# A change to a kernel

A Trainium2 kernel in Tile. Each change is traced through the code before it is run; then its result is given, and at the end why.

## The inputs

From the reference program:

~~~python
D_MODEL = 1024
BATCH = 1
SEQ = 1024
DEPTH = 1
GLA_HEADS = 4
GLA_DK = 64
GLA_DV = 128
GLA_KEY_W = GLA_HEADS * GLA_DK
GLA_VAL_W = GLA_HEADS * GLA_DV
GLA_GATE_RANK = 16
GLA_GATE_NORMALIZER = 16.0
GLA_CHUNK = 64
POOL_GROUPS = 4
POOL_WINDOWS = (2, 4, 8, 16)
POOL_W = D_MODEL // 2
POOL_GW = POOL_W // POOL_GROUPS
IN_WIDTHS = (GLA_KEY_W, GLA_KEY_W, GLA_VAL_W, GLA_VAL_W, GLA_GATE_RANK, POOL_W, D_MODEL, D_MODEL)
D_IN = sum(IN_WIDTHS)
N_GROUPS = 4
EXPERTS_PER_GROUP = 8
N_EXPERTS = N_GROUPS * EXPERTS_PER_GROUP
TOP_K_IN_GROUP = 2
D_EXPERT = 256
MOE_BLOCK = 128
NORM_EPS = 1e-6
MIX_WIDTH = D_MODEL
CONV_WIDTH = MIX_WIDTH // 2
ATTN_HEADS = 8
HEAD_DIM = (MIX_WIDTH - CONV_WIDTH) // ATTN_HEADS
ATTN_WIDTH = ATTN_HEADS * HEAD_DIM
CONV_K = 3
DILATED_CONFIGS = ((128, 1), (512, 4), (2048, 16))
Q_BLOCK = 128
NUM_BUCKETS = 32
MAX_DISTANCE = 1024
EPS = 1e-6
NEG = -1e30
_drawn_inputs = setup_inputs
def setup_inputs(seed=0):
    out = dict(first_inputs(seed))
    for name, value in second_inputs(seed + 1).items():
        if name != "x":
            out[name + "_2"] = value
    return out
def setup_inputs(seed=0):
    import zlib
    import numpy as np
    out = dict(_drawn_inputs(seed))
    spreads = {}
    factors = {'b_router_group': 7.763,
     'b_router_expert': 3.416,
     'conv_b_2': 8.0,
     'q_norm_w_2': 8.0,
     'k_norm_w_2': 8.0,
     'rel_bias_2': 3.091}
    for name, (base, spread) in spreads.items():
        noise = np.random.default_rng([zlib.crc32(name.encode()), seed]).standard_normal(out[name].shape)
        drawn = base * np.exp(spread * noise) if base else spread * noise
        out[name] = __import__('jax').numpy.asarray(drawn.astype(out[name].dtype))
    for name, factor in factors.items():
        out[name] = (out[name] * factor).astype(out[name].dtype)
    return out
~~~

## The kernel

This version passes the check below. Parts that the changes do not touch are left out, as marked.

~~~python
import heapq
import math
from contextlib import ExitStack
import numpy as np
import concourse.bass as bass
import concourse.tile as tile
from concourse import mybir
from concourse.masks import make_identity
from concourse._compat import with_exitstack
F32 = mybir.dt.float32
F32R = mybir.dt.float32r
BF16 = mybir.dt.bfloat16
I32 = mybir.dt.int32
AF = mybir.ActivationFunctionType
OP = mybir.AluOpType
AX = mybir.AxisListType
P = 128
T = 1024
D = 1024
NT = T // P
KC = D // P
EPS = 1e-6
BIG = 1e30
NE = 32
NOB = 21
CAP = 96
QD = 5
D1, D2, D3, D4, D5, D6 = 1, 2, 2, 1, 1, 1
LASTB = 5
NX = 1
AHEAD, FA, KEEP = 5, 3, 2
DILS = (1, 4, 16)
SKEW = 384
NBUCKET = 32
RSQRT_MAGIC = 0x5F3759DF
class Later:
    def __init__(self):
        self.now = 0
        self.n = 0
        self.queue = []
    def at(self, delay, fn):
        heapq.heappush(self.queue, (self.now + delay, self.n, fn))
        self.n += 1
    def step(self, n=1):
        for _ in range(n):
# ... lines 46 to 52 left out
def first_then_second_block(ctx: ExitStack, tc: tile.TileContext, a: dict, out: bass.AP):
    nc = tc.nc
    V, A, G, PE, SY = nc.vector, nc.scalar, nc.gpsimd, nc.tensor, nc.sync
    late = Later()
    C = ctx.enter_context(tc.tile_pool(name="const", bufs=1))
    S = ctx.enter_context(tc.tile_pool(name="small", bufs=2))
    B = ctx.enter_context(tc.tile_pool(name="blocks", bufs=1))
    PS = ctx.enter_context(tc.tile_pool(name="psum", bufs=8, space=bass.MemoryType.PSUM))
# ... lines 61 to 68 left out
    NBLK, NWR, NWH, NEW, NRB = 26, 4, 3, 0, 19
    def blk(name, shape=(P, 2, 512), dtype=F32):
        return B.tile(list(shape), dtype, name=name, tag="blk", bufs=NBLK)
    def psum(shape, name="ps"):
        t = PS.tile([P, 512], F32, name=name, tag="ps")
        n = int(np.prod(shape[1:]))
        v = t[: shape[0], :n]
        if len(shape) == 3:
            v = v.rearrange("p (a b) -> p a b", a=shape[1])
        elif len(shape) == 4:
            v = v.rearrange("p (a b c) -> p a b c", a=shape[1], b=shape[2])
        return v
    def rsqrt(x, n):
        y = S.tile([P, n], F32, name="rsq_y", tag=f"rsy{n}", bufs=6)
        u = S.tile([P, n], F32, name="rsq_u", tag=f"rsu{n}", bufs=3)
        V.tensor_scalar(y.bitcast(I32), x.bitcast(I32), 1, None, op0=OP.logical_shift_right)
        V.tensor_scalar(y.bitcast(I32), y.bitcast(I32), -1, RSQRT_MAGIC, op0=OP.mult, op1=OP.add)
        for _ in range(3):
            V.scalar_tensor_tensor(u, y, -0.5, y, op0=OP.mult, op1=OP.mult)
            V.tensor_mul(u, u, x)
            V.scalar_tensor_tensor(y, u, 1.5, y, op0=OP.add, op1=OP.mult)
        return y
    def mean_rstd(ss, n, width):
        V.tensor_scalar(ss, ss, 1.0 / width, EPS, op0=OP.mult, op1=OP.add)
        return rsqrt(ss, n)
    def raw_w(src, k, n, tag="wr"):
        raw = B.tile([P, k, n], F32, name="wr", tag=tag, bufs=NWR if tag == "wr" else NBLK)
# ... lines 96 to 102 left out
    def split(hi, lo, src, scale=None):
        if scale is None:
            both = A.copy(hi, src), V.tensor_sub(lo, src, hi.bitcast(F32))
        else:
            both = (A.activation(hi, src, AF.Copy, scale=scale),
                    V.scalar_tensor_tensor(lo, src, scale, hi.bitcast(F32), op0=OP.mult, op1=OP.subtract))
        return [i.ins for i in both]
    def split_w(src, k, n, tag="wr", keep=False):
        raw = raw_w(src, k, n, tag)
        hi, lo = split_tiles(k, n, keep)
# ... lines 113 to 118 left out
    def pair(w, c0, kc=KC, later=False):
        raws = [raw_w(w[k0 * P:(k0 + 4) * P, c0:c0 + 256].rearrange("(k p) n -> p k n", p=P), 4, 256)
                for k0 in range(0, kc, 4)]
        def make(m):
            if kc == 4:
                hl = B.tile([P, 2, 4, P], F32R, name="wb", tag="wb", bufs=4)
                hi, lo = hl[:, 0], hl[:, 1]
            else:
                hi, lo = split_tiles(kc, P)
# ... lines 128 to 132 left out
        PE.matmul(ps, lhs[0], rhs[0], start=start, stop=False)
        PE.matmul(ps, lhs[0], rhs[1], start=False, stop=False)
        PE.matmul(ps, lhs[1], rhs[0], start=False, stop=stop)
    def cols_first(w, xT, emit, kc=KC, blocks=None):
        ps = psum((P, 512))
# ... lines 138 to 146 left out
    def low_rank(xT, emit, blocks=None):
        ps = psum((P, 512))
        for k in range(2 if blocks else 0):
            blocks(k)
        for k in range(KC):
            if blocks and k + 2 < KC:
                blocks(k + 2)
            hi, lo = xT.parts[k][:, 0, :], xT.parts[k][:, 1, :]
# ... lines 155 to 180 left out
    halves = [slice(0, 512), slice(512, 1024)]
    class Acts:
        def __init__(self, label):
            self.parts = [blk(f"{label}{k}", dtype=F32R) for k in range(KC)]
            self.r = self.rb = None
# ... lines 186 to 200 left out
        def take(self, dst, ps, scale=1.0):
# ... lines 202 to 218 left out
    raws, n_raw, extra, loads = {}, [0], [], []
    w_experts = (a["w_exp_gate"][0], a["w_exp_up"][0], a["w_exp_down"][0])
    def load_expert(e, after=None):
# ... lines 222 to 228 left out
        for src in srcs:
# ... lines 230 to 233 left out
            raw = pool.tile([P, src.shape[1], src.shape[2]], F32, name="ew", tag=tag, bufs=bufs)
# ... lines 235 to 242 left out
    R = experts.enter_context(tc.tile_pool(name="routing", bufs=1))
    first = ExitStack()
    W = first.enter_context(tc.tile_pool(name="first", bufs=1))
    ident = C.tile([P, P], F32, name="ident")
# ... lines 247 to 259 left out
    def col_scales(cs):
        part = S.tile([P, 4, 4], F32, name="ss16", tag="ss16", bufs=2)
        for c, xc in enumerate(cs):
            sq = blk("sq", (P, 4, 256))
            for i in range(4):
                A.activation(sq[:, i], xc[:, i], AF.Square, accum_out=part[:, i, c:c + 1])
        ss = S.tile([P, 4], F32, name="ss4", tag="ss4", bufs=2)
        V.tensor_reduce(ss, part, axis=AX.X, op=OP.add)
# ... lines 268 to 276 left out
    def row_scales(xs):
        ss = S.tile([P, 4], F32, name="ss4", tag="ss4", bufs=2)
        for i, xt in enumerate(xs):
            sq = blk("sq", (P, D))
            A.activation(sq, xt, AF.Square, accum_out=ss[:, i:i + 1])
        return mean_rstd(ss, 4, D)
    def normed(xs):
        r = row_scales(xs)
        for i, xt in enumerate(xs):
            V.tensor_scalar(xt, xt, r[:, i:i + 1], None, op0=OP.mult)
        return xs
    def turned_rows(parts, n, name, queue):
# ... lines 289 to 297 left out
        def turn():
            ps = psum((P, n))
            PE.transpose(ps, gr, ident[:n, :n])
            t = C.tile([P, n], F32, name=name)
            V.tensor_copy(t, ps)
            return t
        return turn
# ... lines 305 to 307 left out
    def load_low():
        raw = W.tile([P, KC, 16], F32, name="w_low_raw")
        SY.dma_start(raw, w_in[:, 1536:1552].rearrange("(k p) n -> p k n", p=P))
        split(w_low[:, :, :16], w_low[:, :, 16:], raw)
# ... lines 312 to 317 left out
    G.memset(tri, 1.0)
    G.affine_select(out=tri, in_=tri, compare_op=OP.is_ge, fill=0.0, base=0, pattern=[[1, P]], channel_multiplier=-1)
    le_mask = W.tile([P, P], I32, name="le_mask")
    V.tensor_copy(le_mask, tri)
    before = C.tile([P, P], BF16, name="before")
    V.tensor_sub(before, tri, ident)
# ... lines 324 to 326 left out
    V.tensor_scalar(tri16[:, :P], tri, 1.0 / 16, None, op0=OP.mult)
    V.tensor_scalar(tri16[:64, :P], tri16[:64, :P], -1.0 / 16, None, op0=OP.add)
# ... lines 329 to 331 left out
    G.iota(iota_s, pattern=[[1, P]], base=0, channel_multiplier=0, allow_small_or_imprecise_dtypes=True)
    rank8 = C.tile([P, 8], F32, name="rank8")
    V.tensor_scalar(rank8, iota_s[:, :8], -1.0, 8.0, op0=OP.mult, op1=OP.add)
    pcol = C.tile([P, 1], F32, name="pcol")
    G.iota(pcol, pattern=[[1, 1]], base=0, channel_multiplier=1, allow_small_or_imprecise_dtypes=True)
    cnt = W.tile([P, 4, 16], F32, name="cnt")
    for g, wd in enumerate((2, 4, 8, 16)):
        V.tensor_scalar(cnt[:, g, :], iota_s[:, :16], 1.0, float(wd), op0=OP.add, op1=OP.min)
    V.reciprocal(cnt, cnt)
    wa = W.tile([P, 256], F32R, name="wa")
    def load_alpha():
        raw = blk("wa_raw", (P, 256))
        V.memset(raw[96:], 0.0)
        for c in range(0, 96, 16):
            SY.dma_start(raw[c:c + 16, :], a["w_alpha_up"].rearrange("o r n -> (o r) n"))
        for c in (96, 97):
            SY.dma_start(raw[c:c + 1, :], a["b_alpha"])
        def parts():
            low = blk("wa_low", (P, 256))
            V.tensor_copy(wa, raw)
            V.tensor_sub(low, raw, wa.bitcast(F32))
            V.tensor_copy(wa[64:96], low[64:96])
            V.tensor_scalar(wa[96:], raw[96:], ident[96:, 96:97], None, op0=OP.mult)
            V.scalar_tensor_tensor(wa[96:], low[96:], ident[96:, 97:98], wa[96:].bitcast(F32), op0=OP.mult, op1=OP.add)
        return parts
    split_alpha = load_alpha()
    wr = R.tile([P, KC, 72], F32R, name="w_router")
    fold = R.tile([72, 36], F32, name="fold")
    G.memset(fold, 0.0)
    for base in (0, -36):
        G.affine_select(out=fold, in_=fold, compare_op=OP.not_equal, fill=1.0, base=base, pattern=[[-1, 36]],
                        channel_multiplier=1)
    br = R.tile([P, 36], F32, name="b_router")
    g2 = R.tile([P, D], F32, name="g2")
# ... lines 366 to 376 stand in the diff
        SY.dma_start(br[:, 4:], a["b_router_expert"].rearrange("o g e -> o (g e)").to_broadcast([P, 32]))
    strip_d = tc.dram_tile([8, 3, SKEW], F32, name="strip")
    skew_d = tc.dram_tile([P, 8 * 3 * SKEW], F32, name="skew")
    rb = C.tile([NBUCKET + 1, 8], F32, name="rel_bias")
    def bias_strips():
        V.memset(rb, 1.0)
        SY.dma_start(rb[:NBUCKET, :], a["rel_bias_2"])
        V.tensor_scalar(rb[:NBUCKET, :], rb[:NBUCKET, :], -1.0, None, op0=OP.mult)
        pick = blk("pick", (NBUCKET + 1, 2, SKEW)), blk("pick", (NBUCKET + 1, 2, SKEW))
        SY.dma_start(pick[0], a["bucket_rows"][:, :2, :])
        SY.dma_start(pick[1][:, 0, :], a["bucket_rows"][:, 2, :])
        def strips():
            for c in range(3):
                ps = psum((8, SKEW))
                PE.matmul(ps, rb, pick[c // 2][:, c % 2, :], start=True, stop=True)
                st = blk("strip_sb", (8, SKEW))
                V.tensor_copy(st, ps)
                SY.dma_start(strip_d[:, c, :], st)
            SY.dma_start(skew_d, strip_d.rearrange("h c s -> (h c s)").rearrange("(o n) -> o n", o=1)
                         .to_broadcast([P, 8 * 3 * SKEW]))
        late.at(STRIPS, strips)
    x_acc = tc.dram_tile([T, D], F32, name="x_acc")
    h2_d = tc.dram_tile([T, D], F32, name="h2_rows")
    wgt = C.tile([P, 3, NT, 2], BF16, name="wgt")
    posk = C.tile([P, NT, 2], F32, name="posk")
    oh = C.tile([P, NT, 2, NE], BF16, name="oh")
    asg = C.tile([P, NT, NE], BF16, name="asg")
    row_idx = C.tile([P, NE], I32, name="row_idx")
    y_d = tc.dram_tile([2 * T, D], F32, name="y_rows")
    row_wgt = C.tile([P, NE], F32, name="row_wgt")
# ... lines 407 to 409 left out
    rows = [("norm_w", a["norm_w_2"].rearrange("(k p) -> k p", p=P)),
# ... lines 411 to 417 left out
    at = {}
    nrow = 0
    for name, src in rows:
        at[name] = nrow
        nrow += src.shape[0]
    turn_gains = turned_rows([src for _, src in rows], nrow, "gains", G)
    gains = []
    def gain(name, k, n=1):
        if not gains:
            gains.append(turn_gains())
        return gains[0][:, at[name] + k:at[name] + k + n]
    sT = [W.tile([P, 2, 2, P], F32, name=f"sT{i}") for i in range(2)]
    for t in sT:
        G.memset(t, 0.0)
    carry = W.tile([P, 2, P], F32, name="carry")
# ... lines 433 to 491 stand in the diff
        e = R.tile(shape, F32, name="fe", tag=f"fe{n}", bufs=2)
        top = R.tile([P, 4], F32, name="top", tag="top", bufs=4)
        V.tensor_reduce(top, x, axis=AX.X, op=OP.max)
        V.tensor_tensor(e, x, top[:, :, None].to_broadcast(shape), op=OP.is_equal)
        V.tensor_mul(e, e, rank8[:, None, :n].to_broadcast(shape))
        V.tensor_reduce(m, e, axis=AX.X, op=OP.max)
        V.tensor_tensor(onehot, e, m[:, :, None].to_broadcast(shape), op=OP.is_equal)
        return top
    def small(name, shape, dtype=F32):
        return R.tile([P] + list(shape), dtype, name=name, tag=name, bufs=1)
    def route_half(hf):
        ts = slice(4 * hf, 4 * hf + 4)
        lg = lgs[hf]
        gl = lg[:, :, :4]
        ohg = small("ohg", (4, 4))
        gm = first_max(gl, 4, ohg)
        eg = small("eg", (4, 4))
        V.tensor_sub(eg, gl, gm[:, :, None].to_broadcast([P, 4, 4]))
        A.activation(eg, eg, AF.Exp)
        gp = small("gp", (4,))
        V.tensor_reduce(gp, eg, axis=AX.X, op=OP.add)
        V.reciprocal(gp, gp)
        le = small("le", (4, 4, 8))
        V.tensor_mul(le, lg[:, :, 4:].rearrange("p t (g e) -> p t g e", g=4),
                     ohg[:, :, :, None].to_broadcast([P, 4, 4, 8]))
        el = small("el", (4, 8))
        V.tensor_reduce(el, le.rearrange("p t g e -> p t e g"), axis=AX.X, op=OP.add)
        o1, o2 = small("o1", (4, 8)), small("o2", (4, 8))
        e1 = first_max(el, 8, o1)
        V.scalar_tensor_tensor(el, o1, -BIG, el, op0=OP.mult, op1=OP.add)
        e2 = first_max(el, 8, o2)
        for k, o in enumerate((o1, o2)):
            V.tensor_mul(oh[:, ts, k, :].rearrange("p t (g e) -> p t g e", g=4),
                         ohg[:, :, :, None].to_broadcast([P, 4, 4, 8]),
                         o[:, :, None, :].to_broadcast([P, 4, 4, 8]))
        V.tensor_add(asg[:, ts, :], oh[:, ts, 0, :], oh[:, ts, 1, :])
        val = blk("val", (P, 4, 2, 6, NE), BF16)
        A.activation(val[:, :, :, 0, :], oh[:, ts], AF.Copy, scale=pcol)
# ... lines 530 to 536 stand in the diff
        pp = psum((P, 4, NE))
        for i in range(4):
            t = 4 * hf + i
            for tt in range(t):
                PE.matmul(pp[:, i, :], onesb, asg[:, tt, :], start=tt == 0, stop=False)
            PE.matmul(pp[:, i, :], before, asg[:, t, :], start=t == 0, stop=True)
        ex = small("ex", (4,))
        V.tensor_sub(ex, e2, e1)
        A.activation(ex, ex, AF.Exp)
        pr = small("pr", (4, 2, NE))
        V.tensor_mul(pr, oh[:, ts], pp[:, :, None, :].to_broadcast([P, 4, 2, NE]))
        V.tensor_reduce(posk[:, ts, :], pr, axis=AX.X, op=OP.add)
        sels = []
        for i in range(2):
            sel = R.tile([P, 4, P], BF16, name="sel", tag="sel", bufs=2)
# ... lines 552 to 554 left out
            sels.append(sel)
        den = small("den", (4,))
        V.tensor_scalar(den, ex, 1.0, None, op0=OP.add)
        V.reciprocal(den, den)
        w2 = small("w2", (4, 2))
        V.tensor_mul(w2[:, :, 0], gp, den)
        V.tensor_mul(w2[:, :, 1], w2[:, :, 0], ex)
        rest = small("rest", (4, 2))
        V.tensor_copy(wgt[:, 0, ts, :], w2)
# ... lines 564 to 594 stand in the diff
        V.memset(aT[96:].bitcast(F32), 1.0)
        def parts_of(low):
            V.tensor_copy(aT[:32], low[:32])
            V.tensor_sub(aT[32:64], low[:32], aT[:32].bitcast(F32))
            V.tensor_copy(aT[64:96], aT[:32].bitcast(F32))
        def emit_a(ps):
            def scaled():
                h.owe(r0[0])
                low = W.tile([P, 512], F32, name="low", tag="tmp", bufs=4)
                V.tensor_mul(low[:32, :], ps[:32, :], h.rb[:32, :])
                parts_of(low)
            if hf == 0:
                late.at(2 * OWE, scaled)
            else:
                parts_of(ps)
        def turn(k):
            ins = h.block(turn_part, gain1[:, k:k + 1], k)
            if k <= LASTB:
                newest[:] = ins
        low_rank(h, emit_a, None if hf else turn)
# ... lines 615 to 619 left out
        if hf == 1:
            zero = blk("zero", (P, D))
            G.memset(zero, 0.0)
            for i in range(8):
                r0_ = T * (i // 4) + P * (i % 4)
                late.at(2 * i, lambda r0_=r0_: SY.dma_start(y_d[r0_:r0_ + P], zero))
        if hf == 0:
            split_alpha()
            r0.append(col_scales(xc0))
            pw_raw = raw_w(a["pool_w"].rearrange("o g c d -> c (o g) d"), 4, P)
            split(pw[:, 0], pw[:, 1], pw_raw)
        la = blk("la", (P, 4, 256))
        def decay_logs():
            ea = blk("ea", (P, 4, 256))
            for c in (0, 2):
                ps = psum((P, 2, 256))
                for i in range(2):
                    PE.matmul(ps[:, i, :], aT[:, (c + i) * P:(c + i + 1) * P], wa, start=True, stop=True)
                V.tensor_scalar(la[:, c:c + 2, :], ps, 0.0, None, op0=OP.min)
                A.activation(ea[:, c:c + 2, :], ps, AF.Abs)
            A.activation(ea, ea, AF.Exp, scale=-1.0)
            A.activation(ea, ea, AF.Ln, bias=ones, scale=1.0)
            V.tensor_sub(la, la, ea)
        late.at(1 if hf else 2 * OWE, decay_logs)
        qT, kT = blk("qT"), blk("kT")
        for j in range(4):
            def emit_qk(ps, j=j):
                dst, scale = (qT[:, j, :], 0.125) if j < 2 else (kT[:, j - 2, :], 1.0)
                if h.rb is None and hf == 0:
                    late.at(2 * OWE - 2 - 2 * j, lambda: h.take(dst, ps, scale))
                else:
                    h.take(dst, ps, scale)
# ... lines 652 to 659 left out
        def decays():
            for c in range(4):
                ps = psum((P, 2, P + 1))
                for hp in range(2):
                    PE.matmul(ps[:, hp, :], la[:, c, hp * P:(hp + 1) * P], tri16, start=True, stop=True)
                V.tensor_copy(bmid[:, c, :], ps[:, :, P])
                V.tensor_copy(bend[:, c, :], ps[:, :, P - 1])
                for dst, src, sc in ((qd, qT, 1.0), (kd, kT, -1.0)):
                    A.activation(dst[:, c], ps[:, :, :P], AF.Exp, scale=sc)
# ... lines 669 to 675 left out
        late.at(4, decays)
# ... lines 677 to 680 left out
        def scores(c):
            ps = [psum((P, 2, P)) for _ in range(2)]
# ... lines 683 to 694 left out
        def outputs(c):
# ... lines 696 to 721 left out
            sq = W.tile([P, 4, P], F32, name="osq", tag="tmp", bufs=4)
            V.tensor_mul(sq, ov, ov)
            ss = W.tile([P, 4], F32, name="oss", tag="oss", bufs=2)
# ... lines 725 to 728 left out
        def pool(g, w):
# ... lines 730 to 736 left out
            while step < wd:
# ... lines 738 to 741 left out
            V.scalar_tensor_tensor(df, src[:, 16:], 1.0 / wd, up[:, 16:], op0=OP.mult, op1=OP.subtract)
# ... lines 743 to 746 left out
            split(dhl[:, 0, :], dhl[:, 1, :], df)
            mx = blk(f"mix{g}", dtype=F32R)
            mix.append(mx)
            def mixed():
                ps = psum((P, 512))
                mm3(ps, (pw[:, 0, g, :], pw[:, 1, g, :]), (dhl[:, 0, :], dhl[:, 1, :]), True, True)
                split(mx[:, 0, :], mx[:, 1, :], ps, gain("pool_s", g))
            late.at(3, mixed)
# ... lines 755 to 771 left out
        for c in range(4):
            fillers.pop(0)()
# ... lines 774 to 779 left out
        def gated(j):
            pt = psum((P, 512))
            for i in range(4):
                PE.transpose(pt[:, i * P:(i + 1) * P], on[i // 2][:, i % 2, j * P:(j + 1) * P], ident)
            t = W.tile([P, 512], F32, name="ogt", tag="tmp", bufs=4)
            V.scalar_tensor_tensor(t, pt, gain("gla_g", j), rsil[j // 2][:, j % 2, :], op0=OP.mult, op1=OP.mult)
            split(og[j][:, 0, :], og[j][:, 1, :], t)
        for j in range(4):
            late.at(1, lambda j=j: gated(j))
# ... lines 789 to 791 left out
        for jj in range(4):
# ... lines 793 to 795 left out
            for m in range(2):
                j = 2 * jj + m
                sg = [W.tile([P, 512], F32, name="sg", tag="tmp", bufs=4) for _ in range(2)]
# ... lines 799 to 803 left out
                split(mT[j][:, 0, :], mT[j][:, 1, :], sg[0])
        x1 = load_x(hf)
        if hf == 0:
            xn1 = normed(load_x(1))
            hT[1] = Acts("h1_")
            for k in range(KC):
                late.at(7 + k, lambda k=k: hT[1].block(xn1, gain1[:, k:k + 1], k))
        if hf == 1:
            first.close()
            extra.append(experts.enter_context(tc.tile_pool(name="extra", bufs=1)))
            return last_rows(mT, x1)
        for q in range(2):
            def emit(ps, i):
                dst = x1[i][:, halves[q]]
                V.tensor_add(dst, dst, ps)
# ... lines 819 to 825 stand in the diff
            for i in range(4):
                sl = slice(i * P, (i + 1) * P)
                for k in (k0, k0 + 1):
                    mm3(tiles[i], (mT[k][:, 0, sl], mT[k][:, 1, sl]), w(k), k == 0, k == KC - 1)
            late.step(2)
        for i in range(4):
            dst = x1[i][:, halves[0]]
            V.tensor_add(dst, dst, tiles[i])
        w = wide(w_out, 512, keep=KEEP)
        for i in range(4):
            sl = slice(i * P, (i + 1) * P)
            ps = psum((P, 512))
            for k in range(KC):
                mm3(ps, (mT[k][:, 0, sl], mT[k][:, 1, sl]), w(k), k == 0, k == KC - 1)
                if k == KC // 2 - 1:
# ... lines 841 to 850 stand in the diff
    half(1)
# ... lines 852 to 864 stand in the diff
                                    bounds_check=T - 1, oob_is_err=False).ins
    def put_rows(src, place, n):
        G.indirect_dma_start(out=y_d, out_offset=bass.IndirectOffsetOnAxis(ap=place[:n], axis=0),
                             in_=src[:n], in_offset=None, bounds_check=2 * T - 1, oob_is_err=False)
    xT, gu, act, aT, yp = {}, {}, {}, {}, {}
    def fetch(e):
        return gather_rows(xg[e % (FA + 1)], row_idx[:, e:e + 1], CAP)
    def turn_rows(e):
        xv = xg[e % (FA + 1)].rearrange("p (c k) -> p k c", k=KC)
        hi, lo = [E.tile([P, KC, CAP], F32R, name="xh", tag="xh", bufs=4) for _ in range(2)]
        for q in range(2):
            ps = psum((P, 4, CAP))
            for i in range(4):
                PE.transpose(ps[:, i, :], xv[:CAP, 4 * q + i, :], ident[:CAP, :CAP])
            split(hi[:, 4 * q:4 * q + 4, :], lo[:, 4 * q:4 * q + 4, :], ps)
        xT[e] = hi, lo
    n_split = [0]
    def expert_tiles(k, n):
# ... lines 883 to 885 left out
        return [E.tile([P, k, n], F32R, name="ehl", tag="ehl", bufs=2 * NX) for _ in range(2)]
    def into(e, i):
# ... lines 888 to 890 left out
        for q in range(2):
            hi, lo = expert_tiles(4, 256)
            split(hi, lo, raws[e][2 * i + q])
            for kk in range(4):
                k = 4 * q + kk
                mm3(gu[e][:, i, :], (xh[:, k, :], xl[:, k, :]), (hi[:, kk, :], lo[:, kk, :]), k == 0, k == KC - 1)
        if i == 0:
            act[e] = E.tile([P, 256], F32, name="act", tag="act", bufs=2)
# ... lines 899 to 901 left out
    def turn_act(e):
        av = act[e].rearrange("p (c k) -> p k c", k=2)
        ps = psum((P, 2, CAP))
        for k in range(2):
            PE.transpose(ps[:, k, :], av[:CAP, k, :], ident[:CAP, :CAP])
        aT[e] = [E.tile([P, 2, CAP], F32R, name="ah", tag="ah", bufs=4) for _ in range(2)]
        split(aT[e][0], aT[e][1], ps)
    def down(e):
        ah, al = aT[e]
        yps = [psum((CAP, 512)) for _ in range(2)]
        for k in range(2):
            hi, lo = expert_tiles(2, 512)
            split(hi, lo, raws[e][4 + k])
            for n in range(2):
                mm3(yps[n], (ah[:, k, :], al[:, k, :]), (hi[:, n, :], lo[:, n, :]), k == 0, k == 1)
        yt = blk("yt", (P, D))
        for n in range(2):
            A.activation(yt[:CAP, halves[n]], yps[n], AF.Copy, scale=row_wgt[:CAP, e:e + 1])
        if e < NE - 1:
            put_rows(yt, row_place[:, e:e + 1], CAP)
        else:
            yhl = [blk("yhl", (P, D), F32R) for _ in range(2)]
            for n in range(2):
                split(yhl[0][:CAP, halves[n]], yhl[1][:CAP, halves[n]], yt[:CAP, halves[n]])
            last_y.extend([yt] + yhl)
    last_y = []
    last_place = E.tile([P, 1], I32, name="last_place")
    picks = []
    def place_last():
        at = E.tile([P, 5], F32, name="last_at")
        picks.append(blk("picks", (P, 512), F32R))
        V.tensor_copy(last_place, row_place[:, NE - 1:NE])
        V.tensor_copy(at[:, 4:], row_idx[:, NE - 1:NE])
        for i in range(4):
            V.tensor_scalar(at[:, i:i + 1], at[:, 4:], float(-P * i), None, op0=OP.add)
            V.tensor_scalar(picks[0][:, i * P:(i + 1) * P], iota_s, at[:, i:i + 1], None, op0=OP.is_equal)
    def add_last(c):
        for y in yc2[c]:
            V.tensor_add(xc2[c], xc2[c], y)
        for j in range(2):
            ps = psum((P, 2, 256))
            for i in range(2):
                b = 2 * j + i
                for part in range(2):
                    PE.matmul(ps[:, i, :], picks[0][:CAP, b * P:(b + 1) * P], last_y[1 + part][:CAP, 256 * c:256 * c + 256],
                              start=part == 0, stop=part == 1)
            V.tensor_add(xc2[c][:, 2 * j:2 * j + 2, :], xc2[c][:, 2 * j:2 * j + 2, :], ps)
    fetched = [fetch(e) for e in range(FA)]
    load_expert(4, after=fetched[0])
    turn_rows(0)
    iota_e = iota_s[:, :NE]
    cnt_e = E.tile([P, NE], F32, name="cnt_e")
    more = E.tile([P, NE], F32, name="more")
    scan = [E.tile([P, NE], F32, name=f"scan{i}") for i in range(2)]
    n_more = E.tile([P, 1], I32, name="n_more")
    number = E.tile([P, 1], F32, name="number")
    def count_more():
        cp = psum((P, NE))
        for t in range(NT):
            PE.matmul(cp, onesb, asg[:, t, :], start=t == 0, stop=t == NT - 1)
        V.tensor_copy(cnt_e, cp)
        V.tensor_scalar(more, cnt_e, float(CAP), None, op0=OP.is_gt)
        for j in range(1, T // P):
            V.scalar_tensor_tensor(more, cnt_e, float(CAP + P * j), more, op0=OP.is_gt, op1=OP.add)
        V.tensor_copy(scan[0], more)
        step, cur = 1, 0
        while step < NE:
            V.tensor_copy(scan[1 - cur][:, :step], scan[cur][:, :step])
            V.tensor_add(scan[1 - cur][:, step:], scan[cur][:, step:], scan[cur][:, :NE - step])
            step, cur = 2 * step, 1 - cur
        V.tensor_copy(n_more, scan[cur][:, NE - 1:NE])
        V.memset(number, 0.0)
        return scan[cur]
    for e in range(NE):
        if e + FA < NE:
            fetch(e + FA)
        if e + AHEAD < NE:
# ... lines 979 to 981 left out
        if e == NE - 4:
            place_last()
        into(e, 0)
        if e + 1 < NE:
# ... lines 986 to 991 left out
    turn_act(NE - 1)
    down(NE - 1)
    xc2, turn_part2 = load_cols(x_acc, "x2c")
    end_reg = nc.values_load(n_more[0:1, 0:1], min_val=0, max_val=NOB)
    with tc.For_i(0, end_reg, 1):
        mine = E.tile([P, NE], F32, name="mine")
        left = E.tile([P, NE], F32, name="left")
        V.tensor_scalar(left, ends, number, None, op0=OP.is_gt)
        V.tensor_sub(mine, ends, more)
        V.tensor_scalar(mine, mine, number, None, op0=OP.is_le)
        V.tensor_mul(mine, mine, left)
        part = E.tile([P, 2], F32, name="part")
        V.tensor_mul(left, mine, iota_e)
        V.tensor_reduce(part[:, 0:1], left, axis=AX.X, op=OP.add)
        V.tensor_sub(left, more, ends)
        V.tensor_scalar(left, left, number, None, op0=OP.add)
        V.tensor_mul(left, left, mine)
        V.tensor_reduce(part[:, 1:2], left, axis=AX.X, op=OP.add)
        which = E.tile([P, 1], I32, name="which")
        V.tensor_copy(which, part[:, 0:1])
        begin = E.tile([P, 1], F32, name="begin")
        V.tensor_scalar(begin, part[:, 1:2], float(P), float(CAP), op0=OP.mult, op1=OP.add)
        e_reg = nc.values_load(which[0:1, 0:1], engines=[mybir.EngineType.SP], min_val=0, max_val=NE - 1)
        pos = E.tile([P, NT, 2], F32, name="pos")
        V.tensor_scalar(pos, posk, begin, None, op0=OP.subtract)
        hit = blk("hit", (P, NT * 2, NE))
        V.tensor_mul(hit, oh.rearrange("p t k e -> p (t k) e"), mine[:, None, :].to_broadcast([P, NT * 2, NE]))
        mark = E.tile([P, NT, 2], F32, name="mark")
        V.tensor_reduce(mark.rearrange("p t k -> p (t k)"), hit, axis=AX.X, op=OP.add)
        rv = E.tile([P, NT, 2, 6], BF16, name="rv")
        V.tensor_scalar(rv[:, :, :, 0], mark, pcol, None, op0=OP.mult)
# ... lines 1023 to 1031 stand in the diff
                sel = E.tile([P, P], BF16, name="lsel", tag="lsel", bufs=2)
                V.tensor_scalar(sel, iota_s, pos[:, t, k:k + 1], None, op0=OP.is_equal)
                PE.matmul(sp, sel, rv[:, t, k, :], start=t == 0 and k == 0, stop=t == NT - 1 and k == 1)
# ... lines 1035 to 1041 stand in the diff
        for q in range(2):
            ps = psum((P, 4, P))
            for i in range(4):
                PE.transpose(ps[:, i, :], xv[:, 4 * q + i, :], ident)
            A.copy(lx[:, 4 * q:4 * q + 4, :], ps)
        lgu = psum((P, 2, 256))
        for i, w in enumerate((wg, wu)):
            src = w[bass.ds(e_reg, 1)].rearrange("o (p k) n -> p (o k) n", p=P)
            for q in range(2):
                wt = blk("lwt", (P, 4, 256))
                SY.dma_start(wt, src[:, 4 * q:4 * q + 4, :])
                for kk in range(4):
                    k = 4 * q + kk
                    PE.matmul(lgu[:, i, :], lx[:, k, :], wt[:, kk, :], start=k == 0, stop=k == KC - 1)
        lact = E.tile([P, 256], F32, name="act", tag="act", bufs=2)
# ... lines 1057 to 1059 left out
        ps = psum((P, 2, P))
        for k in range(2):
            PE.transpose(ps[:, k, :], av[:, k, :], ident)
        laT = E.tile([P, 2, P], F32, name="laT")
        A.copy(laT, ps)
        src = wd[bass.ds(e_reg, 1)].rearrange("o (p k) n -> p (o k) n", p=P)
        lyp = [psum((P, 512)) for _ in range(2)]
        for k in range(2):
            wt = blk("lwt", (P, 1, 1024))
            SY.dma_start(wt, src[:, k:k + 1, :])
            for n in range(2):
                PE.matmul(lyp[n], laT[:, k, :], wt[:, 0, halves[n]], start=k == 0, stop=k == 1)
        lyt = blk("lyt", (P, D))
        for n in range(2):
            A.activation(lyt[:, halves[n]], lyp[n], AF.Copy, scale=lw)
        put_rows(lyt, lp, P)
        V.tensor_scalar(number, number, 1.0, None, op0=OP.add)
    yc2 = []
    for c in range(4):
        yc2.append([])
        for k in range(2):
            yt = blk("y2c", (P, 4, 256))
            SY.dma_start(yt, y_d[T * k:T * k + 512, 256 * c:256 * c + 256].rearrange("(i p) n -> p i n", p=P))
            yc2[c].append(yt)
    put_rows(last_y[0], last_place, CAP)
    experts.close()
    xb_d = tc.dram_tile([T, D], F32, name="xb_rows")
    att = ExitStack()
    W = att.enter_context(tc.tile_pool(name="attn", bufs=1))
    def load_x2():
        xs = []
        for t in range(4, NT):
            xt = blk(f"x2_{t}", (P, D))
            SY.dma_start(xt, x_acc[t * P:(t + 1) * P])
            for k in range(2):
                yt = blk("y2", (P, D))
                SY.dma_start(yt, y_d[T * k + t * P:T * k + (t + 1) * P])
                V.tensor_add(xt, xt, yt)
            xs.append(xt)
        return xs
    def both_scales(ss):
        r1 = mean_rstd(ss[:, 0, :], 4, D)
        V.tensor_mul(ss[:, 1, :], ss[:, 1, :], r1)
        V.tensor_mul(ss[:, 1, :], ss[:, 1, :], r1)
        r2 = mean_rstd(ss[:, 1, :], 4, D)
        V.tensor_mul(r2, r2, r1)
        return r1, r2
    def second_scales(xs):
        ss = S.tile([P, 2, 4], F32, name="ss24", tag="ss24", bufs=2)
        us = []
        for i, xt in enumerate(xs):
            sq = blk("sq", (P, D))
            A.activation(sq, xt, AF.Square, accum_out=ss[:, 0, i:i + 1])
            u = blk("u2", (P, D))
            V.tensor_mul(u, xt, gf)
            A.activation(sq, u, AF.Square, accum_out=ss[:, 1, i:i + 1])
            us.append(u)
        r1, r2 = both_scales(ss)
        for i, (xt, u) in enumerate(zip(xs, us)):
            t = 4 + i
            V.tensor_scalar(xt, u, r2[:, i:i + 1], None, op0=OP.mult)
            V.tensor_scalar(u, u, r1[:, i:i + 1], None, op0=OP.mult)
            G.dma_start(xb_d[t * P:(t + 1) * P], u)
    def second_cols(cs):
        part = S.tile([P, 2, 4, 4], F32, name="ss32", tag="ss32", bufs=1)
        us = []
        for c, xc in enumerate(cs):
            sq, u = blk("sq", (P, 4, 256)), blk("u2", (P, 4, 256))
            V.tensor_mul(u, xc, gf[:, None, 256 * c:256 * c + 256].to_broadcast([P, 4, 256]))
            for i in range(4):
                A.activation(sq[:, i], xc[:, i], AF.Square, accum_out=part[:, 0, i, c:c + 1])
                A.activation(sq[:, i], u[:, i], AF.Square, accum_out=part[:, 1, i, c:c + 1])
            us.append(u)
        ss = S.tile([P, 2, 4], F32, name="ss24", tag="ss24", bufs=2)
        V.tensor_reduce(ss, part, axis=AX.X, op=OP.add)
# ... lines 1135 to 1154 left out
    def conv(hf, cc):
# ... lines 1156 to 1169 left out
        def up(m):
            us[m] = W.tile([P, 512], F32, name="cu", tag="tmp", bufs=NTMP)
            first = (hf, cc, m) == (0, 0, 0)
            turn = turn2 if first else None
# ... lines 1174 to 1227 left out
    def queries_keys(hf):
        for iqk, (dst, c0) in enumerate(((qT, 2048), (kT, 2560))):
            pair_rows = []
            def emit(ps, i, dst=dst, iqk=iqk, pair_rows=pair_rows):
# ... lines 1232 to 1238 left out
                ss = W.tile([P, 8], F32, name="qss", tag="qss", bufs=2)
# ... lines 1240 to 1247 left out
                if i % 2:
                    two = pair_rows[-2:]
                    def turn(j):
                        pt = psum((P, 2, 2, P))
                        for b in range(2):
                            for x in range(2):
                                hp = 2 * j + x
                                PE.transpose(pt[:, x, b, :], two[b][:, hp * P:(hp + 1) * P], ident)
                        for x in range(2):
                            A.activation(dst[2 * j + x][:, (t - 1) * P:(t + 1) * P].rearrange("p (i q) -> p i q", i=2),
                                         pt[:, x], AF.Copy, scale=qg[:, iqk:iqk + 1])
# ... lines 1259 to 1300 left out
    def load_values(hp, cfg, pr):
        c0 = hp * P
        v = hd[hp]["v"][cfg, pr] = W.tile([P, 3, P], F32, name="vt", tag="vt", bufs=4)
        if cfg == 0:
            lo, hi = 256 * pr - 64, 256 * pr + 320
# ... lines 1306 to 1339 left out
    def powers(hp, cfg, pr):
# ... lines 1341 to 1343 left out
        sp = [psum((P, 2, 256)) for _ in range(2)]
# ... lines 1345 to 1468 left out
    def turn_weights(n, kp):
        raw = w2[n, kp]
# ... lines 1471 to 1474 left out
        tag, bufs = ("wr", NWR) if spare else ("blk", NBLK)
# ... lines 1476 to 1492 left out
        ps = psum((P, 512))
# ... lines 1494 to 1567 left out
def host_consts():
    rows = np.zeros((NBUCKET + 1, 3, SKEW), np.float32)
# ... lines 1570 to 1599 left out
~~~

## The check

Each version is built for the chip and then run in the instruction-level simulator with its race detector on. The run must end, and the outputs must be finite and agree with the reference within bounds. A version can fail by a data race, a semaphore race, a deadlock, NaN or inf, wrong values, a read of memory that it has not written, or a refusal by the build. The simulator fills memory that was never written with NaN and refuses most reads of bytes that still belong to an earlier tile. Tile gives a tile its slot at its first write; tiles of one tag take their slots in the order in which the code first writes them, while other ready work may be reordered; a deadlock over slots is found when the kernel is built.

## Change 1, to the kernel above

~~~diff
--- before.py
+++ after.py
@@ -366,11 +366,11 @@
     def load_router():
         SY.dma_start(g2, a["norm2_g"].to_broadcast([P, D]))
         raw = blk("wr_raw", (P, KC, 36))
-        SY.dma_start(raw[:, :, :4], a["w_router_group"].rearrange("o (p k) g -> (o p) k g", p=P))
+        SY.dma_start(raw[:, :, :4], a["w_router_group"].rearrange("o (k p) g -> p (o k) g", p=P))
         for g in range(4):
-            SY.dma_start(raw[:, :, 4 + 8 * g:12 + 8 * g], a["w_router_expert"][0, g].rearrange("(p k) e -> p k e", p=P))
+            SY.dma_start(raw[:, :, 4 + 8 * g:12 + 8 * g], a["w_router_expert"][0, g].rearrange("(k p) e -> p k e", p=P))
         g2k = R.tile([P, KC], F32, name="g2k")
-        SY.dma_start(g2k, a["norm2_g"].rearrange("o (p k) -> (o p) k", p=P))
+        SY.dma_start(g2k, a["norm2_g"].rearrange("o (k p) -> p (o k)", p=P))
         V.tensor_mul(raw, raw, g2k[:, :, None].to_broadcast([P, KC, 36]))
         split(wr[:, :, :36], wr[:, :, 36:], raw)
         SY.dma_start(br[:, :4], a["b_router_group"].to_broadcast([P, 4]))
@@ -433,59 +433,81 @@
     tails = W.tile([P, 4, 16], F32, name="tails")
     V.memset(tails, 0.0)
     pw = W.tile([P, 2, 4, P], F32R, name="pw")
-    slot_ps = []
+    sums = []
     r0 = []
     lgs = {}
-    turned, unscaled = set(), []
+    class Rows:
+        def __init__(self, t, x1):
+            self.t, self.x1 = t, x1
+            self.ss = S.tile([P, 2], F32, name="ss1", tag="ss1", bufs=4)
+            self.hi, self.lo = [blk("x1T", (P, KC, P), F32R) for _ in range(2)]
+            if t % 4 == 0:
+                lgs[t // 4] = small("lg", (4, 36))
+        def squares(self, q):
+            sq = blk("sq", (P, 512))
+            A.activation(sq, self.x1[:, halves[q]], AF.Square, accum_out=self.ss[:, q:q + 1])
+            if q == 0:
+                V.tensor_scalar(self.ss[:, :1], self.ss[:, :1], 1.0 / D, EPS, op0=OP.mult, op1=OP.add)
+        def scale(self):
+            V.scalar_tensor_tensor(self.ss[:, 1:], self.ss[:, 1:], 1.0 / D, self.ss[:, :1], op0=OP.mult, op1=OP.add)
+            self.r = rsqrt(self.ss[:, 1:], 1)
+        def turn(self, q):
+            ps = psum((P, 4, P))
+            for k in range(4 * q, 4 * q + 4):
+                PE.transpose(ps[:, k % 4, :], self.x1[:, k * P:(k + 1) * P], ident)
+            split(self.hi[:, 4 * q:4 * q + 4, :], self.lo[:, 4 * q:4 * q + 4, :], ps)
+        def gained(self, q):
+            if q == 0:
+                self.h2 = blk("h2", (P, D))
+            V.tensor_mul(self.h2[:, halves[q]], self.x1[:, halves[q]], g2[:, halves[q]])
+        def scaled(self):
+            t = self.t
+            if t == NT - 1:
+                A.activation(self.h2, self.h2, AF.Copy, scale=self.r)
+            else:
+                self.h2 = blk("h2", (P, D))
+                V.scalar_tensor_tensor(self.h2, self.x1, self.r, g2, op0=OP.mult, op1=OP.mult)
+            G.dma_start(h2_d[t * P:(t + 1) * P], self.h2)
+        def logits(self):
+            t = self.t
+            ps = psum((72, P))
+            for k in range(KC):
+                PE.matmul(ps, wr[:, k, :], self.hi[:, k, :], start=k == 0, stop=k == KC - 1)
+                if k + 1 < KC:
+                    PE.matmul(ps[:36], wr[:, k, :36], self.lo[:, k, :], start=False, stop=False)
+                if k + 2 == KC:
+                    PE.matmul(ps[:36], wr[:, k + 1, :36], self.lo[:, k + 1, :], start=False, stop=False)
+            lt = R.tile([72, P], F32, name="lgT", tag="lgT", bufs=2)
+            V.tensor_copy(lt, ps)
+            if t >= NT - 2:
+                self.scaled()
+            late.at(D3 if t < 4 else D6, lambda: self.folded(lt))
+        def folded(self, lt):
+            t = self.t
+            lp = psum((P, 36))
+            PE.matmul(lp, lt, fold, start=True, stop=True)
+            V.scalar_tensor_tensor(lgs[t // 4][:, t % 4, :], lp, self.r, br, op0=OP.mult, op1=OP.add)
+            if t % 4 == 3:
+                route_half(t // 4)
+            if t < NT - 2:
+                self.scaled()
     def route_rows(t, x1):
-        ss = S.tile([P, 1], F32, name="ss1", tag="ss1", bufs=4)
-        sq = blk("sq", (P, D))
-        A.activation(sq, x1, AF.Square, accum_out=ss)
-        r = mean_rstd(ss, 1, D)
-        if t < NT - 1:
-            G.dma_start(x_acc[t * P:(t + 1) * P], x1)
-        xv = x1.rearrange("p (c k) -> p k c", k=KC)
-        hi, lo = [blk("x1T", (P, KC, P), F32R) for _ in range(2)]
-        if t % 4 == 0:
-            lgs[t // 4] = small("lg", (4, 36))
+        rows = Rows(t, x1)
+        for q in range(2):
+            rows.squares(q)
+        rows.scale()
+        G.dma_start(x_acc[t * P:(t + 1) * P], x1)
         def turn():
             for q in range(2):
-                ps = psum((P, 4, P))
-                for i in range(4):
-                    PE.transpose(ps[:, i, :], xv[:, 4 * q + i, :], ident)
-                split(hi[:, 4 * q:4 * q + 4, :], lo[:, 4 * q:4 * q + 4, :], ps)
-            late.at(D2 if t < 4 else D5, logits)
-            turned.add(t)
-            while unscaled:
-                unscaled.pop()()
-        def logits():
-            ps = psum((72, P))
-            for k in range(KC):
-                PE.matmul(ps, wr[:, k, :], hi[:, k, :], start=k == 0, stop=k == KC - 1)
-                if k + 1 < KC:
-                    PE.matmul(ps[:36], wr[:, k, :36], lo[:, k, :], start=False, stop=False)
-                if k + 2 == KC:
-                    PE.matmul(ps[:36], wr[:, k + 1, :36], lo[:, k + 1, :], start=False, stop=False)
-            lt = R.tile([72, P], F32, name="lgT", tag="lgT", bufs=2)
-            V.tensor_copy(lt, ps)
-            late.at(D3 if t < 4 else D6, lambda: folded(lt))
-        def folded(lt):
-            lp = psum((P, 36))
-            PE.matmul(lp, lt, fold, start=True, stop=True)
-            V.scalar_tensor_tensor(lgs[t // 4][:, t % 4, :], lp, r, br, op0=OP.mult, op1=OP.add)
-            if t % 4 == 3:
-                route_half(t // 4)
-            def scaled_rows():
-                h2 = blk("h2", (P, D))
-                V.scalar_tensor_tensor(h2, x1, r, g2, op0=OP.mult, op1=OP.mult)
-                G.dma_start(h2_d[t * P:(t + 1) * P], h2)
-                if t == NT - 1:
-                    G.dma_start(x_acc[t * P:(t + 1) * P], x1)
-            if t == NT - 2 and NT - 1 not in turned:
-                unscaled.append(scaled_rows)
-            else:
-                scaled_rows()
+                rows.turn(q)
+            late.at(D2 if t < 4 else D5, rows.logits)
         late.at(D1 if t < 4 else D4, turn)
+    def route_last_rows(rows):
+        rows.squares(1)
+        rows.gained(1)
+        rows.turn(1)
+        rows.scale()
+        rows.logits()
     def first_max(x, n, onehot):
         shape = [P, 4, n]
         m = R.tile([P, 4], F32, name="fm", tag="fm", bufs=2)
@@ -530,7 +552,7 @@
         for i in range(4):
             A.activation(val[:, i, :, 1, :], oh[:, 4 * hf + i], AF.Copy, scale=float(4 * hf + i + 1))
         for k in range(2):
-            A.activation(val[:, :, k, 5, :], oh[:, ts, k, :], AF.Copy, scale=float(k))
+            A.activation(val[:, :, k, 2, :], oh[:, ts, k, :], AF.Copy, scale=float(k))
         late.at(1 if hf else PLACES, lambda: places(hf, val, gp, e1, e2))
     def places(hf, val, gp, e1, e2):
         ts = slice(4 * hf, 4 * hf + 4)
@@ -564,31 +586,40 @@
         V.tensor_sub(rest, w2, wgt[:, 0, ts, :])
         V.tensor_copy(wgt[:, 1, ts, :], rest)
         V.tensor_sub(wgt[:, 2, ts, :], rest, wgt[:, 1, ts, :])
-        V.tensor_mul(val.rearrange("p t k v e -> p (t k) v e")[:, :, 2:5, :],
+        V.tensor_mul(val.rearrange("p t k v e -> p (t k) v e")[:, :, 3:, :],
                      oh[:, ts].rearrange("p t k e -> p (t k) e")[:, :, None, :].to_broadcast([P, 8, 3, NE]),
                      wgt[:, :, ts, :].rearrange("p j t k -> p (t k) j")[:, :, :, None].to_broadcast([P, 8, 3, NE]))
         late.at(1 if hf else PLACES, lambda: slots(hf, val, sels))
     def slots(hf, val, sels):
-        if hf == 0:
-            slot_ps.append(psum((P, 6, NE)))
-        for i in range(4):
-            t = 4 * hf + i
-            for k in range(2):
-                PE.matmul(slot_ps[0].rearrange("p a b -> p (a b)"), sels[i // 2][:, 2 * (i % 2) + k, :],
-                          val[:, i, k].rearrange("p a b -> p (a b)"),
-                          start=t == 0 and k == 0, stop=t == NT - 1 and k == 1)
-    def row_tables(idx, place, w, ps, n, pool):
+        for v0 in (0, 3):
+            ps = psum((P, 3, NE))
+            for i in range(4):
+                for k in range(2):
+                    PE.matmul(ps.rearrange("p a b -> p (a b)"), sels[i // 2][:, 2 * (i % 2) + k, :],
+                              val[:, i, k, v0:v0 + 3].rearrange("p a b -> p (a b)"),
+                              start=i == 0 and k == 0, stop=i == 3 and k == 1)
+            if hf == 0:
+                sums.append(R.tile([P, 3, NE], F32, name=f"sums{v0}"))
+                V.tensor_copy(sums[-1], ps)
+            else:
+                sv = sums[v0 // 3]
+                V.tensor_add(sv, sv, ps)
+                if v0 == 0:
+                    sums.append(extra[0].tile([P, NE], I32, name="row_place"))
+                    row_places(row_idx, sums[2], sv, NE, R)
+                else:
+                    row_weights(row_wgt, sv[:, 0, :], sv[:, 1, :], sv[:, 2, :])
+    def row_places(idx, place, sv, n, pool):
         f = pool.tile([P, n], F32, name="ri_f", tag=f"rif{n}", bufs=1)
         e = pool.tile([P, n], F32, name="ri_e", tag=f"rie{n}", bufs=1)
-        sv = pool.tile([P, 6, n], F32, name="ri_s", tag=f"ris{n}", bufs=1)
-        V.tensor_copy(sv, ps)
         V.tensor_scalar(e, sv[:, 1, :], 0.0, float((1 << 20) + P), op0=OP.is_equal, op1=OP.mult)
         V.scalar_tensor_tensor(f, sv[:, 1, :], float(P), sv[:, 0, :], op0=OP.mult, op1=OP.add)
         V.scalar_tensor_tensor(idx, f, -float(P), e, op0=OP.add, op1=OP.add)
-        V.scalar_tensor_tensor(f, sv[:, 5, :], float(T), f, op0=OP.mult, op1=OP.add)
+        V.scalar_tensor_tensor(f, sv[:, 2, :], float(T), f, op0=OP.mult, op1=OP.add)
         V.scalar_tensor_tensor(place, f, -float(P), e, op0=OP.add, op1=OP.add)
-        V.tensor_add(e, sv[:, 2, :], sv[:, 3, :])
-        V.tensor_add(w, e, sv[:, 4, :])
+    def row_weights(w, a, b, c):
+        V.tensor_add(w, a, b)
+        V.tensor_add(w, w, c)
     def half(hf):
         h = hT[hf]
         aT = W.tile([P, 512], F32R, name="aT", tag="aT", bufs=1)
@@ -819,7 +850,13 @@
                 if q == 1:
                     late.at(2 * i, lambda: route_rows(4 * hf + i, x1[i]))
             rows_first(wide(w_out, 512 * q), mT, emit)
+    xg = []
+    def clear_rows(n):
+        for _ in range(n):
+            xg.append(blk("xg", (P, D)))
+            G.memset(xg[-1], 0.0)
     def last_rows(mT, x1):
+        final = []
         w = wide(w_out, 0)
         tiles = [psum((P, 512)) for _ in range(4)]
         for k0 in range(0, KC, 2):
@@ -841,10 +878,18 @@
                     late.step()
             dst = x1[i][:, halves[1]]
             V.tensor_add(dst, dst, ps)
-            route_rows(4 + i, x1[i])
+            if i < 3:
+                route_rows(4 + i, x1[i])
+            else:
+                route_last_rows(final[0])
             if i == 0:
                 for e in range(2):
                     load_expert(e)
+            if i == 1:
+                final.append(Rows(NT - 1, x1[3]))
+                final[0].squares(0)
+                final[0].gained(0)
+                late.at(1, lambda: final[0].turn(0))
             late.step()
     half(0)
     bias_strips()
@@ -852,13 +897,10 @@
     load_expert(2)
     load_expert(3)
     late.flush()
-    row_place = extra[0].tile([P, NE], I32, name="row_place")
-    row_tables(row_idx, row_place, row_wgt, slot_ps[0], NE, R)
     wg, wu, wd = w_experts
     E = extra[0]
-    xg = [blk(f"xg{i}", (P, D)) for i in range(FA + 1)]
-    for t in xg:
-        G.memset(t, 0.0)
+    row_place = sums[2]
+    clear_rows(FA + 1 - len(xg))
     def gather_rows(dst, idx, n):
         return G.indirect_dma_start(out=dst[:n], out_offset=None, in_=h2_d,
                                     in_offset=bass.IndirectOffsetOnAxis(ap=idx[:n], axis=0),
@@ -1023,9 +1065,9 @@
         for t in range(NT):
             V.tensor_scalar(rv[:, t, :, 1], mark[:, t, :], float(t + 1), None, op0=OP.mult)
         for j in range(3):
-            V.tensor_mul(rv[:, :, :, 2 + j], mark, wgt[:, j])
+            V.tensor_mul(rv[:, :, :, 3 + j], mark, wgt[:, j])
         for k in range(2):
-            V.tensor_scalar(rv[:, :, k, 5], mark[:, :, k], float(k), None, op0=OP.mult)
+            V.tensor_scalar(rv[:, :, k, 2], mark[:, :, k], float(k), None, op0=OP.mult)
         sp = psum((P, 6))
         for t in range(NT):
             for k in range(2):
@@ -1035,7 +1077,10 @@
         li = E.tile([P, 1], I32, name="li")
         lw = E.tile([P, 1], F32, name="lw")
         lp = E.tile([P, 1], I32, name="lp")
-        row_tables(li, lp, lw, sp.rearrange("p (a b) -> p a b", b=1), 1, E)
+        sv = E.tile([P, 6, 1], F32, name="lsv")
+        V.tensor_copy(sv[:, :, 0], sp)
+        row_places(li, lp, sv, 1, E)
+        row_weights(lw, sv[:, 3, :], sv[:, 4, :], sv[:, 5, :])
         gather_rows(xg[0], li, P)
         xv = xg[0].rearrange("p (c k) -> p k c", k=KC)
         lx = blk("lx", (P, KC, P))
~~~

### Trace

1. The hunks in order.
- `load_router`: router weights and `g2k` move from `(p k)` to `(k p)` row order.
- `route_rows` becomes class `Rows`: `ss1` grows to [P, 2], squares by halves, contiguous transposes, `gained`, `scaled`, `route_last_rows`; the `x_acc` store is now only in `route_rows`.
- `route_half`: the k flag moves from `val` column 5 to 2.
- `places`, `slots`: weights move to columns 3 to 5; the long-lived `slot_ps` becomes two PSUM tiles per half plus SBUF `sums`; `row_tables` splits into `row_places` and `row_weights`.
- `clear_rows`, `final` added.
- `last_rows`: tile 7 is handled by `Rows(NT - 1, x1[3])` and `route_last_rows`.
- After `late.flush()`: `row_place = sums[2]`, `xg` through `clear_rows`.
- Overflow loop: `rv` columns follow the new order; `lsv` added.

2. Router layout. `raw[p, k]` now holds feature k·128 + p, for the group weights, the expert weights and `g2k` alike. `turn` transposes `self.x1[:, k * P:(k + 1) * P]`, so `hi[p, k, :]` is feature k·128 + p too. The two agree. `turn(0)` covers k = 0..3, columns 0..511, the first half only; `turn(1)` covers k = 4..7. The `g2k` load is 128 × 8 four-byte runs, 1024 descriptors, far under the 65,535 per engine limit in the Trainium skill, "DMA: Bandwidth & Descriptors". The expert path reads `h2_d` rows, whose layout is untouched, so its `(c k)` view still matches its weights.

3. The scale. `squares(0)` gives ss0 = Σ₀/D + EPS. `scale` gives ss1 = Σ₁/D + ss0, the full mean plus EPS. `rsqrt(self.ss[:, 1:], 1)` then yields the former `r`. Both columns are written by `accum_out` before the vector reads.

4. Is the first half of `x1[3]` final when `Rows(7)` starts at i == 1? The loop `dst = x1[i][:, halves[0]]; V.tensor_add(dst, dst, tiles[i])` runs for all four i before the second loop, so `squares(0)`, `gained(0)` and `turn(0)` see final values. `turn(0)` is queued with delay 1 and the `late.step()` calls at i = 1 and i = 2 bring it due before i = 3. At i = 3 the second half is added, then `squares(1)`, `gained(1)`, `turn(1)`, `scale`, `logits`. In `logits`, t = 7 ≥ 6 calls `scaled`, which scales `h2` in place by `self.r` and stores `h2_d[896:1024]`. For t = 6, `scaled` comes from `logits`; for t < 6, from `folded`. All eight blocks of `h2_d` are stored.

5. Slot order. `Rows(7)` asks for `ss1`, `hi`, `lo` early. Writes to `ss1` come in the order t = 4, 5, 7, 6 with four slots; each earlier tile is released after its `rsqrt`, so none waits on a later write. `rsy1` has six slots; `r` of tile t is last read in `folded` or `scaled`, a few steps later. The `blk` tag gains about three live tiles for tile 7 (`hi`, `lo`, `h2`) out of 26; the total cannot be formed, since the allocations of `wide` and `load_expert` are left out. Removing `slot_ps` frees the PSUM bank that it held from `slots(0)` until `row_tables` had read it.

6. Does `route_half(1)` see all four rows of `lgs[1]`? `folded(7)` is queued at i = 3 with D6 = 1. Tile 6: `turn` is queued at the end of i = 2 with D4 = 1 and runs at that trip's last step; `logits` (D5 = 1) runs at the mid step of i = 3 and queues `folded(6)` with delay 1. `folded(7)` is queued after it for the same tick, and the heap orders by `self.n`, so `folded(6)` goes first. The body of `step` is left out, so the tick is not exact, but tile 6 stays ahead on this count.

7. `val` columns. Column 0 is p, 1 is t + 1, 2 is k, 3..5 are the weight parts; all six are written before `slots`. Each `psum((P, 3, NE))` is 96 columns in its own bank, eight matmuls, `start` at i = 0, k = 0. After half 0, `sums` = [sums0, sums3]. In half 1, `sums[0]` and `sums[3 // 3]` are accumulated, and `row_place` is appended as `sums[2]`. `extra[0]` exists by then, appended before `last_rows`. `row_places` reads columns 0, 1, 2 of `sums0`, and `row_weights` the three of `sums3`. Each slot has one contributor, so sums are exact. `V.tensor_add(sv, sv, ps)` has a single PSUM input, which is legal.

8. Overflow loop. `rv` columns match: 2 is k, 3..5 weights; `lsv` is copied from `sp` before both helpers read it. `clear_rows(4 - 0)` makes and zeroes four `xg` tiles as before.

9. Who writes `x_acc`? Before, `route_rows` stored tiles 0..6 under `if t < NT - 1`, and `scaled_rows` stored tile 7 under `if t == NT - 1: G.dma_start(x_acc[...], x1)`. Now the only store is `G.dma_start(x_acc[t * P:(t + 1) * P], x1)` in `route_rows`. It is called for t = 0..3 from `half(0)` and, by `if i < 3`, for t = 4, 5, 6. Tile 7 goes through `squares`, `gained`, `turn`, `scale`, `logits`, `scaled`, `folded`; the only DMA among these targets `h2_d`. The left-out lines are unchanged and did not carry this store before. Rows 896..1023 of `x_acc` are therefore never written.

10. Who reads them? `load_cols(x_acc, "x2c")` has its body left out; its companions use rows 0..511. `load_x2` runs `for t in range(4, NT)` with `SY.dma_start(xt, x_acc[t * P:(t + 1) * P])`; at t = 7 it loads rows 896..1023. Memory never written holds NaN. If that load goes through, `V.tensor_add(xt, xt, yt)` keeps it NaN, `second_scales` squares it and stores to `xb_d`, and it flows to keys, values and output rows 896..1023. The call of `load_x2` is left out, but it is the only printed reader of the second half of `x_acc`.

11. Weighing. Layout, scales, tables and the loop close in steps 2 to 8; `blk` slot pressure is a small open risk at build. The missing store of tile 7 is certain on every schedule. The first event is the DMA read of unwritten DRAM in `load_x2`. Whether that read is itself refused or only the NaN is reported later, the Trainium skill does not say. The stated refusal is for bytes that belong to an earlier tile, while these DRAM rows were never written and so are filled with NaN. The forecast is a failure by NaN, with a flagged unwritten read as the close alternative.

Verdict before the run: it produces NaN or inf (chance of passing: 3 in 100).

### Result

The version produced NaN or inf.

~~~text
NonfiniteError: x_acc_164 has 131072 nan elements, 100%
~~~

## Trying a fix

Steps 9 and 10 found it: `x_acc_164` is the `x_acc` tile, and 131072 NaN elements are 128 × 1024, all of rows 896 to 1023. `route_last_rows` has to store `rows.x1` there, after both halves are added.

~~~diff
--- before.py
+++ after.py
@@ -509,4 +509,5 @@
         rows.scale()
         rows.logits()
+        G.dma_start(x_acc[rows.t * P:(rows.t + 1) * P], rows.x1)
     def first_max(x, n, onehot):
         shape = [P, 4, n]
~~~

The call comes after the second `V.tensor_add` on `x1[3]`, so the store sends finished rows, and nothing printed changes `x1[3]` later. It follows the `h2_d` store, as before the change. It adds no tile, but it holds the `blk` slot of `x1[3]` until the store ends; no printed earlier work waits on that slot. The remaining risk is a value error in the later attention part that NaN hid. Chance of passing: 93 in 100.

The patched version passed the check.

The run confirms that storing tile 7 closes the NaN and that no value error beyond the check's bounds lay behind it; the patched version was not run on a chip. The patch cures the fault and takes back no part of the change. It places the store ahead of the first `fetch` calls in the code, on the same `G` queue. Another place for the store might be after `fetched = [fetch(e) for e in range(FA)]`, with `final` made visible there. It would hold the slot of `x1[3]` longer, which the left-out lines do not let one count.

## Why change 1 failed

The rule comes from the check: memory that was never written is filled with NaN, so every row range that is loaded needs a writer. Before the change, `scaled_rows` protected rows 896 to 1023 with `if t == NT - 1: G.dma_start(x_acc[t * P:(t + 1) * P], x1)`, while `route_rows` stored the other tiles. The message does not name the reading instruction; the likely one is the load in `load_x2` at t = 7. A chip would be harmed too, as the code settles: the load would bring in whatever those DRAM rows held and add it into the second block's input (not run).

The trace in hindsight. Step 9 decided it by listing the writers of `x_acc`; step 10 named the likely reader. Step 10 calls `load_x2` "the only printed reader of the second half of `x_acc`"; that rests on taking `load_cols(x_acc, "x2c")` to read rows 0 to 511, inferred from its companions, its body being left out. Steps 5, 6 and 10 rested on left-out lines and said so. The message settles the question left open in step 11: the unwritten rows are reported as NaN, on `x_acc` itself. The `blk` slot doubt closes, since the failing version and the patched version both built. No second fault showed: the patched version keeps the change's layouts, scales and tables and passes in the simulator.

To carry over. When one tile of a loop is moved to its own special path, list every DRAM store the common path and the removed branches made for that tile, and confirm that each row range later loaded still has a writer.
